# A change to a kernel

A Trainium2 kernel in Tile. Each change is traced through the code before it is run; then its result is given, and at the end why.

## The inputs

From the reference program:

~~~python
D_MODEL = 1024
BATCH = 1
SEQ = 256
DEPTH = 2
N_A_LAYERS = DEPTH // 2
N_B_LAYERS = DEPTH - N_A_LAYERS
LRU_WIDTH = 1280
LRU_BLOCK = 256
LRU_HEADS = LRU_WIDTH // LRU_BLOCK
CONV_WIDTH = 4
LRU_C = 8.0
N_HEADS = 8
N_KV_HEADS = 4
HEAD_DIM = 128
KV_GROUP = N_HEADS // N_KV_HEADS
MOBA_BLOCK = 256
MOBA_TOPK = 3
Q_CHUNK = 16
REL_BUCKETS = 32
REL_MAX_DIST = 128
D_FF = -(-8 * D_MODEL // (3 * 256)) * 256
RMS_EPS = 1e-6
NEG_INF = -1e30
PLE_DIM = 256
D_MIX = D_MODEL
MLA_HEADS = 8
MLA_NOPE = 64
MLA_ROPE = 32
MLA_V = 64
Q_LORA = 256
KV_LORA = 128
DIL_HEADS = 8
DIL_HEAD_DIM = 64
DIL_CONFIGS = ((128, 1), (512, 4), (2048, 16))
D_FF_2 = 2816
MACARON = 0.5
ROPE_THETA = 10000.0
EPS = 1e-6
Q_BLOCK = 128
NEG = -1e30
N_NORMS = 8
MLA_WIDTH = MLA_HEADS * MLA_V
DIL_WIDTH = DIL_HEADS * DIL_HEAD_DIM
N_IN = Q_LORA + KV_LORA + MLA_ROPE + 3 * DIL_WIDTH
_drawn_inputs = setup_inputs
def setup_inputs(seed=0):
    out = dict(first_inputs(seed))
    for name, value in second_inputs(seed + 1).items():
        if name != "x":
            out[name + "_2"] = value
    return out
def setup_inputs(seed=0):
    import zlib
    import numpy as np
    out = dict(_drawn_inputs(seed))
    spreads = {}
    factors = {'norm_mix': 8.0,
     'norm_ffn': 6.23,
     'lru_b_gates': 8.0,
     'kv_mod_b': 3.214,
     'kv_norm': 8.0,
     'rel_bias': 3.537,
     'q_norm_2': 8.0,
     'kv_norm_2': 4.403,
     'group_out_norm_2': 3.312}
    for name, (base, spread) in spreads.items():
        noise = np.random.default_rng([zlib.crc32(name.encode()), seed]).standard_normal(out[name].shape)
        drawn = base * np.exp(spread * noise) if base else spread * noise
        out[name] = __import__('jax').numpy.asarray(drawn.astype(out[name].dtype))
    for name, factor in factors.items():
        out[name] = (out[name] * factor).astype(out[name].dtype)
    return out
~~~

## The kernel

This version passes the check below. Parts that the changes do not touch are left out, as marked.

~~~python
import math
from bisect import insort
from contextlib import ExitStack
import numpy as np
import concourse.bass as bass
import concourse.bacc as bacc
import concourse.tile as tile
from concourse import mybir
from concourse.bass_utils import run_bass_kernel_spmd
FT = mybir.dt.float32
FR = mybir.dt.float32r
I32 = mybir.dt.int32
AF = mybir.ActivationFunctionType
OP = mybir.AluOpType
AX = mybir.AxisListType
P = 128
T = 256
D = 1024
KD = 8
# ... lines 20 to 23 left out
CH = 16
EPS = 1e-6
MASKED = -1e30
GRP = 6
def rows(a, k, cols):
    return a[k * P:(k + 1) * P, cols]
def span(n):
    return slice(n * P, (n + 1) * P)
class Phase:
    def __init__(self, kind, order, src, nk):
        self.kind, self.order, self.src, self.nk = kind, order, src, nk
        self.base = None
def dense(nu, nk, src, first=GRP):
# ... lines 37 to 41 left out
    return dense(nu, nk, src, first=0)
def moving(nk, src, units=1, width=4):
    return Phase("V", [(n * width + u, k) for n in range(units) for k in range(nk) for u in range(width)], src, nk)
# ... lines 45 to 65 left out
def gate_up(g, u, i):
    def src(a, n, k):
        j, c = divmod(n, 8)
        m = j * 4 + c % (4 if j < 5 else 2)
        return rows(a[u if c >= (4 if j < 5 else 2) else g][i], k, span(m))
    return moving(KD, src, 11)
def plan():
    ph = {}
    ph["lx"] = Phase("T", [(u, k) for k in range(4) for u in range(KL)]
                     + [(u, k) for v in range(0, KL, 2) for k in range(4, KD) for u in (v, v + 1)],
                     lambda a, u, k: rows(a["lru_w_in"][0], k, span(KL + u)), KD)
    ph["lg"] = Phase("T", [(h * 4 + u, k) for h in range(5) for u in range(4) for k in range(2)],
                     lambda a, n, k: rows(a["lru_w_gates"][0, n // 4], k, span(n % 4)), 2)
# ... lines 79 to 90 stand in the diff
        ph[f"b{l}gu0"] = gate_up("ffn_gate_2", "ffn_up_2", (l, 0))
        ph[f"b{l}dn0"] = moving(KF, lambda a, u, k, l=l: rows(a["ffn_down_2"][l, 0], k, span(u)), 1, 8)
        ph[f"b{l}vd"] = moving(KD, lambda a, u, k, l=l: rows(a["w_in_2"][l], k, slice(C2 + 1024 + u * P, C2 + 1152 + u * P)))
        ph[f"b{l}za"] = dense(6, KD, lambda a, u, k, l=l: rows(a["w_in_2"][l], k, z_cols(u)))
        ph[f"b{l}zb"] = inner(6, KD, lambda a, u, k, l=l: rows(a["w_in_2"][l], k, z_cols(6 + u)))
        ph[f"b{l}kn"] = inner(4, 1, lambda a, u, k, l=l: rows(a["w_kv_up_2"][l], k, kn_cols(u)))
        ph[f"b{l}vm"] = moving(1, lambda a, u, k, l=l: rows(a["w_kv_up_2"][l], k, v_cols(u)))
        ph[f"b{l}q"] = inner(8, 2, lambda a, u, k, l=l: rows(a["w_q_up_2"][l], k, q_cols(u)))
        ph[f"b{l}o"] = moving(8, lambda a, u, k, l=l: rows(a["w_out_2"][l], (k + 4) % 8, span(u)), 1, 8)
        ph[f"b{l}gu1"] = gate_up("ffn_gate_2", "ffn_up_2", (l, 1))
# ... lines 101 to 111 left out
def stream(a):
    out = np.zeros((NCH, P, CH, P), np.float32)
    for p in PLAN.values():
        for j, (u, k) in enumerate(p.order):
            c, b = divmod(p.base + j, CH)
            out[c, :, b, :] = p.src(a, u, k)
    return out.reshape(NCH, P, CH * P)
MODS = [("m", 0, 1), ("m", 0, 0), ("m", 0, 2), ("m", 0, 4), ("m", 0, 3), ("m", 0, 5),
        ("kv", 0, 0), ("kv", 0, 1),
        ("m", 1, 1), ("m", 1, 0), ("m", 1, 2), ("m", 1, 4), ("m", 1, 3), ("m", 1, 5)]
# ... lines 122 to 130 stand in the diff
def mod_stream(a):
    out = []
    for v, i in MOD_PART:
        kind, l, j = MODS[v]
# ... lines 135 to 142 stand in the diff
    return np.ascontiguousarray(np.concatenate(out))
def vec_list(a):
    return [("nm", a["norm_mix"]), ("nf", a["norm_ffn"]), ("kn", a["kv_norm"]), ("fn", a["final_norm"]),
            ("cw", a["lru_conv_w"]), ("cb", a["lru_conv_b"]), ("bg", a["lru_b_gates"]), ("lam", a["lru_lambda"]),
            ("c", a["c"]), ("mb", a["mod_b"]), ("kmb", a["kv_mod_b"]), ("ng", a["norm_gains_2"]),
            ("qn", a["q_norm_2"]), ("kvn", a["kv_norm_2"]), ("go", a["group_out_norm_2"])]
VEC_SIZES = [("nm", 16), ("nf", 16), ("kn", 8), ("fn", 8), ("cw", 40), ("cb", 10), ("bg", 20), ("lam", 10),
             ("c", 8), ("mb", 96), ("kmb", 16), ("ng", 128), ("qn", 4), ("kvn", 2), ("go", 16), ("cst", 16)]
# ... lines 151 to 198 left out
        self.real = None
        self.users = 0
        self.free_at = 0.0
class View:
    def __init__(self, mem, base, dims, off, part, dtype, chain):
        self.mem, self.base, self.dims, self.off = mem, base, dims, off
        self.part, self.dtype, self.chain = part, dtype, chain
# ... lines 206 to 210 left out
        part, off, dims = self.part, self.off, []
# ... lines 212 to 228 left out
    def bitcast(self, dt):
        return View(self.mem, self.base, self.dims, self.off, self.part, dt, self.chain + [("bitcast", dt)])
    def split(self, n):
        (size, st), = self.dims
        return View(self.mem, self.base, [(size // n, st * n), (n, st)], self.off, self.part, self.dtype,
                    self.chain + [("split", n)])
# ... lines 235 to 238 left out
    def flat(self):
        n = self.dims[0][0] * self.dims[1][0]
        return View(self.mem, self.base, [(n, 1)], self.off, self.part, self.dtype, self.chain + [("flat", None)])
    def to_broadcast(self, shape):
        v = View(self.mem, self.base, self.dims, self.off, self.part, self.dtype, self.chain + [("bc", shape)])
        v.dims = [(n, st if st and m == n else (st if m == n else 0)) for (m, st), n in zip(self.dims, shape[1:])]
        return v
    def region(self):
        return self.part[0], self.part[1], self.off, self.off + sum((n - 1) * st for n, st in self.dims) + 1
    def real(self):
        a = self.base(self.mem)
        for kind, x in self.chain:
            if kind == "idx":
                a = a[x]
            elif kind == "bitcast":
                a = a.bitcast(x)
            elif kind == "split":
                a = a.rearrange("p (a b) -> p a b", b=x)
            elif kind == "split_last":
                a = a.rearrange("p a (b c) -> p a b c", c=x)
            elif kind == "flat":
                a = a.rearrange("p a b -> p (a b)")
            else:
                a = a.to_broadcast(x)
        return a
# ... lines 264 to 283 left out
class Recorder:
# ... lines 285 to 294 left out
    def fixed(self, real, shape, dtype):
        m = Mem()
        m.real = real
        return self.view(m, lambda mem: mem.real, shape, dtype)
# ... lines 299 to 317 left out
    def add(self, eng, fn, writes, reads, cost, lat, after=None):
        o = Op()
        o.eng, o.fn, o.cost, o.lat = eng, fn, cost, lat
        o.seq, o.first, o.lead, o.table = len(self.ops), False, 1e9, None
# ... lines 322 to 349 left out
    def latest(self):
# ... lines 351 to 356 left out
        for o in reversed(self.ops):
            end = big
            for s in o.succ:
                lag = 0.0 if s.eng == o.eng == "tensor" else o.lat
                end = min(end, s.late - lag)
            for m in o.mems:
                f = first.get((m.tag, m.seq + len(self.slots[m.tag]) - 1))
                if f is not None and f.seq > o.seq:
                    end = min(end, f.late - o.lat)
            if o.eng == "tensor":
                if nxt is not None:
                    end = min(end, nxt.late)
                nxt = o
            o.late = -1e6 if o.first else end - o.cost
    def order(self):
# ... lines 372 to 378 left out
        pending = engines
# ... lines 380 to 392 left out
        def start_of(o, e):
# ... lines 394 to 402 left out
            for tag, ms in need.items():
                slots = self.slots[tag]
                _, done, first = self.count[tag]
# ... lines 406 to 411 left out
        total = len(self.ops)
# ... lines 413 to 416 left out
        table = {"exp", "sigmoid", "sqrt", "sin"}
        while total:
            best = None
            for e, lst in pending.items():
                tmin, cand = None, []
                for o in lst[:48]:
                    if o.late > reached + (min(lead, o.lead) if lead < 1e6 else lead):
                        continue
# ... lines 425 to 432 stand in the diff
                if tmin is None:
                    continue
                for t, o in cand:
                    if t <= tmin + 0.05:
                        break
                if best is None or t < best[0]:
                    best = (t, e, o)
            if best is None and lead < 1e6:
                lead = 1e9
                continue
            lead = self.LEAD
            if best is None:
# ... lines 445 to 455 stand in the diff
                o.end = t + clock.take(t, o.cost)
            free[e] = o.end
            if e == "tensor":
                reached = max(reached, o.late)
            if o.epoch is not None:
                left[o.epoch] -= 1
                now[2] = max(now[2], o.end + o.lat)
                while now[0] < len(self.epochs) and left[now[0]] == 0:
                    for tag, make in self.late_slots if now[0] == 0 else ():
                        self.slots[tag].append((now[2], len(self.slots[tag]) + 100, make))
# ... lines 466 to 492 left out
    def keep_busy(self, out, clock, a, b):
        bank = [s for s in self.slots["bank"] if s[0] <= a]
# ... lines 495 to 509 left out
TABLE_LOAD = 1.28
# ... lines 511 to 537 left out
class Engine:
    def __init__(self, rec, name):
        self.rec, self.name = rec, name
    def __getattr__(self, method):
        rec, name = self.rec, self.name
        def call(*args, after=None, slow=0.0, share=1, lead=1e9, **kw):
# ... lines 544 to 547 left out
            if method == "dma_start":
# ... lines 549 to 552 left out
                cost, lat = (0.1, 3.0) if name == "scalar" else (0.1 + n * 4 / 355e3, 2.5)
                lat += slow
            else:
                cost, lat = cost_of(name, method, out, reads, kw)
                cost /= share
            def fn():
                real = lambda v: v.real() if isinstance(v, View) else v
# ... lines 560 to 574 left out
class Halved:
# ... lines 576 to 578 left out
        return self.t[:, t, part, k * P:(k + 1) * P]
    def moved(self, k, part):
        return self.t[:, :, part, k * P:(k + 1) * P]
    def shape(self, ps):
# ... lines 583 to 588 stand in the diff
    def run(self, stop=None):
        with ExitStack() as ctx:
            self.memory(ctx)
# ... lines 592 to 596 left out
    def memory(self, ctx):
        tc, rec = self.tc, self.nc
        self.keep = ctx.enter_context(tc.tile_pool(name="keep", bufs=1))
        psum = ctx.enter_context(tc.tile_pool(name="psum", bufs=1, space=bass.MemoryType.PSUM))
        dram = ctx.enter_context(tc.tile_pool(name="dram", bufs=1, space=bass.MemoryType.DRAM))
        for tag, n, shape, dt, reserve in (("raw", 4, [P, CH * P], FT, None), ("whi", 5, [P, CH * P // 2], FR, None),
                                           ("wlo", 5, [P, CH * P // 2], FR, None), ("xhl", 1, [P, 2, 2, D], FR, None),
                                           ("sm", 32, [P, KL], FT, 2), ("n", 11, [P, 512], FT, 2),
                                           ("rb", 1, [P, T], FT, None), ("acc", 4, [P, T], FT, None),
                                           ("macc", 3, [P, D], FT, None)):
            rec.slot_tag(tag, [self.keep.tile(shape, dt, name=f"{tag}{i}") for i in range(n)], reserve)
# ... lines 608 to 613 stand in the diff
        self.opened = e
        pools, tc = self.pools, self.tc
        if e:
            self.part.close()
        self.part = pools.enter_context(ExitStack())
        pool = self.part.enter_context(tc.tile_pool(name=f"part{e}", bufs=1))
        for i, (m, shape, dt) in enumerate(self.nc.epochs[e]):
            m.real = pool.tile(shape, dt, name=f"part{e}_{i}")
    def const(self, shape, name, dt=FT):
        return self.nc.fixed(self.keep.tile(shape, dt, name=name), shape, dt)
# ... lines 624 to 627 left out
    def bank(self):
        return self.nc.slot("bank", [P, 512], FT)
    def tmp(self):
        return self.wide(T)
    def wide(self, n=512):
        return self.nc.slot("n", [P, 512], FT)[:, :n]
    def row(self):
        return self.nc.slot("macc", [P, D], FT)
# ... lines 636 to 641 left out
    def vec(self, name, i, n=1):
        o = VOFF[name] + i
        return self.vecs[:, o:o + n]
    def xn(self, t, h):
        return self.x[:, t, h * 512:(h + 1) * 512]
    def later(self, d, fn, mem=None, t=None, ks=()):
        self.pending.append((self.pe + d, fn, mem, t, ks))
    def run_due(self):
        due = [p for p in self.pending if p[0] <= self.pe]
        self.pending = [p for p in self.pending if p[0] > self.pe]
        for p in due:
            p[1]()
# ... lines 654 to 656 left out
        self.pending = [p for p in self.pending if not hit(p)]
# ... lines 658 to 673 left out
    def split(self, c):
        nc = self.nc
        while self.n_split <= min(c, 2 * NCH - 1):
            i = self.n_split
            self.prefetch(i // 2)
            n = CH * P // 2
            r = self.raw[i // 2][:, (i % 2) * n:(i % 2 + 1) * n]
            h, l = nc.slot("whi", [P, n], FR), nc.slot("wlo", [P, n], FR)
            step = n // 2 if self.fine else n
            for a in range(0, n, step):
                b = slice(a, a + step)
                nc.scalar.activation(h[:, b], r[:, b], AF.Copy)
                nc.vector.tensor_sub(l[:, b], r[:, b], h[:, b].bitcast(FT))
            self.w[i] = (h, l)
            self.n_split += 1
# ... lines 689 to 694 left out
    def mod(self, kind, l, j):
        v = MODS.index((kind, l, j))
        while any(w == v for w, _ in JOBS[self.n_job:]) or (self.job is not None and JOBS[self.n_job - 1][0] == v):
            for _ in self.job or self.start_job():
                pass
            self.job = None
        return self.mod_rows[v] if v in MOD_ROW else self.mods[:, v * 8:(v + 1) * 8]
    def start_job(self):
        v, i = JOBS[self.n_job]
# ... lines 704 to 710 stand in the diff
        self.nc.sync.dma_start(r, self.ins["wm"][MOD_PART[v, i] + part], slow=slow)
        return r
    def mod_col(self, v):
        nc = self.nc
        m = self.small(KD)
        for part in range(4):
            raw = self.mod_raw(v, 0, part, 0.0)
            for s in range(2):
                k = part * 2 + s
                w = raw[:, s * D:(s + 1) * D]
                nc.vector.tensor_tensor_reduce(w, w, self.crow, 1.0, 0.0, op0=OP.mult, op1=OP.add,
                                               accum_out=m[:, k:k + 1])
# ... lines 723 to 760 stand in the diff
            self.nc.tensor.matmul(ps[32 * s:32 * s + 32], self.cs[:, k:k + 1].to_broadcast([P, 32]),
                                  raw[:, s * 512:(s + 1) * 512], start=(part == 0), stop=(part == 1))
    def mod_pe(self, v, i):
# ... lines 764 to 785 stand in the diff
        m = self.small(4)
        nc.vector.tensor_reduce(m, pt.split(P)[:, :, ::32], axis=AX.X, op=OP.add)
        self.mod_done(v, m, 4 * i, 4)
    def mod_done(self, v, sums, o, n):
        nc = self.nc
        kind, l, j = MODS[v]
        b = self.vec("kmb", j * 8 + o, n) if kind == "kv" else self.vec("mb", l * 48 + j * 8 + o, n)
        m = self.mods[:, v * 8 + o:v * 8 + o + n]
        nc.vector.tensor_add(m, sums, b)
# ... lines 795 to 800 stand in the diff
        return g
    def mm3(self, ps, w, x, k, start, stop, shared=False):
        (wh, wl), mm = w, self.nc.tensor.matmul
        ps = x.shape(ps)
        kw = {"skip_group_check": True} if shared else {}
        mm(ps, wh, x.moved(k, 0), start=start, stop=False, **kw)
        mm(ps, wh, x.moved(k, 1), start=False, stop=False, **kw)
        mm(ps, wl, x.moved(k, 0), start=False, stop=stop, **kw)
        self.pe += 0.36
        self.run_due()
    def units(self, name, x, evict, each=1):
        for _ in self.steps(name, x, evict, each=each):
# ... lines 813 to 819 stand in the diff
            if u not in ps:
                b = u - u % each
                first = b not in ps
                ps[u] = self.bank() if first else ps[b][:, T:]
                seen[u] = 0
# ... lines 825 to 833 stand in the diff
        nk = p.nk
        cut = 0 if tail is None else nk - tail
        order = [(k, t, h) for k in range(cut) for t in range(2) for h in range(halves)]
        order += [(k, t, h) for t in range(2) for h in range(halves) for k in range(cut, nk)]
        ps, w = {}, {}
        mm = self.nc.tensor.matmul
        for k, t, h in order:
            if (k, h) not in w:
                w[k, h] = self.block(p.base + ((unit * nk + k) * halves + h) * 4, 4)
            if (t, h) not in ps:
                ps[t, h] = self.bank()
# ... lines 845 to 847 left out
            mm(o, x.held(at(k), t, 0), wl, start=False, stop=False)
            mm(o, x.held(at(k), t, 1), wh, start=False, stop=(k == nk - 1))
            self.pe += 0.68
            if k == nk - 1:
                evict(t, h, o)
            self.run_due()
    def turned(self, t, src, outs, k0=0):
        self.spread(t, self.transposed(src), outs, k0)
    def transposed(self, src):
        xt = self.bank()[:, :src.shape[1]]
        for j in range(src.shape[1] // P):
            self.nc.tensor.transpose(xt[:, j * P:(j + 1) * P], src[:, j * P:(j + 1) * P], self.ident)
        return xt
    def spread(self, t, xt, outs, k0, by_scalar=False):
        nc = self.nc
        n = xt.shape[1] // P
        for dst, g, sh in outs:
            u = xt[:, :n * P]
            bc = lambda c: c[:, k0:k0 + n, None].to_broadcast([P, n, P])
            if by_scalar:
                v = self.wide(n * P)
                for j in range(n):
                    a = slice(j * P, (j + 1) * P)
                    nc.scalar.activation(v[:, a], u[:, a], AF.Identity, scale=g[:, k0 + j:k0 + j + 1],
                                         bias=sh[:, k0 + j:k0 + j + 1])
                u, g, sh = v, None, None
            if g is not None:
                v = self.wide(n * P)
                nc.vector.tensor_mul(v.split(P), u.split(P), bc(g))
                u = v
            if sh is not None:
                nc.vector.tensor_add(u.split(P), u.split(P), bc(sh))
            hi, lo = (dst.t[:, t, i, k0 * P:(k0 + n) * P] for i in range(2))
            nc.scalar.activation(hi, u, AF.Copy)
            nc.vector.tensor_sub(lo, u, hi.bitcast(FT))
    def turn_x(self, t, srcs, outs, d):
        def go():
            for h in range(2):
                self.turned(t, srcs[h], outs, 4 * h)
        for dst, _, _ in outs[:1]:
            self.later(d, go, dst.mem, t, range(KD))
    def sumsq(self, acc, src, first=False):
        nc = self.nc
        if first:
            nc.scalar.activation(acc, src, AF.Square)
        else:
            s = self.tmp()
            nc.scalar.activation(s, src, AF.Square)
            nc.vector.tensor_add(acc, acc, s)
    def squares(self, n):
        acc = (self.acc_tile(), self.acc_tile()) if n > 1 else (self.acc_tile(),)
        def add(k, src):
            if k == n - 1:
                self.sumsq(acc[-1], src, True)
            else:
                self.sumsq(acc[0], src, k == 0)
# ... lines 904 to 907 left out
        ps = self.bank()
        m = self.small(2 * n)
        first = None
        for i, (acc, f) in enumerate(accs):
# ... lines 912 to 917 left out
        for i, (acc, f) in enumerate(accs):
# ... lines 919 to 929 left out
    def rstd(self, ss, f, eps=EPS):
        nc = self.nc
        c, m, r = self.small(1), self.small(1), self.small(1)
        if isinstance(eps, View):
            nc.vector.scalar_tensor_tensor(c, ss[:, 0:1], f, eps, op0=OP.mult, op1=OP.add)
        else:
            nc.vector.tensor_scalar(c, ss[:, 0:1], f, eps, op0=OP.mult, op1=OP.add)
        nc.vector.scalar_tensor_tensor(m, ss[:, 1:2], f, c, op0=OP.mult, op1=OP.add)
        nc.gpsimd.tensor_tensor(r, m, self.mhalf[:, :1], op=OP.pow)
        return r, m
    def square(self, src, ss, h):
        self.nc.scalar.activation(self.wide(src.shape[1]), src, AF.Square, accum_out=ss[:, h:h + 1])
# ... lines 942 to 949 left out
    def add_gated(self, g, then):
        nc = self.nc
        ss = {}
        def evict(t, h, ps):
            v = self.wide()
            nc.vector.tensor_mul(v, ps, g[:, h * 512:(h + 1) * 512])
            nc.vector.tensor_add(self.xn(t, h), self.xn(t, h), v)
            if h == 0:
                ss[t] = self.small(2)
            self.square(self.xn(t, h), ss[t], h)
            if h == 1:
                then(t, ss[t])
        return evict
    def add_normed(self, g, f, then, eps=None):
        nc = self.nc
        ss, held = {}, {}
        def evict(t, h, ps):
            if h == 0:
                ss[t], held[t] = self.small(2), []
            self.square(ps, ss[t], h)
            v = self.wide()
            nc.vector.tensor_mul(v, ps, g[:, h * 512:(h + 1) * 512])
            held[t].append(v)
            if h == 1:
                self.add_scaled(t, held[t], self.rstd(ss[t], f, eps[t] if eps else EPS)[0], then)
        return evict
    def add_scaled(self, t, v, r, then):
        s2 = self.small(2)
        for i in range(2):
            self.nc.vector.scalar_tensor_tensor(self.xn(t, i), v[i], r, self.xn(t, i), op0=OP.mult, op1=OP.add)
            self.square(self.xn(t, i), s2, i)
        then(t, s2)
    def modulate(self, outs, d=3.4):
        def then(t, ss):
            r = self.rstd(ss, 1.0 / D)[0]
            srcs = []
            for h in range(2):
                v = self.wide()
                self.nc.vector.tensor_scalar(v, self.xn(t, h), r, None, op0=OP.mult)
                srcs.append(v)
            self.turn_x(t, srcs, outs, d)
        return then
    def gained(self, outs, d=3.6):
        self.r, self.mean = {}, {}
        r, mean = self.r, self.mean
        def then(t, ss):
            r[t], mean[t] = self.rstd(ss, 1.0 / D)
            self.turn_x(t, [self.xn(t, 0), self.xn(t, 1)], outs, d)
        return then
    def body(self):
        nc, ins = self.nc, self.ins
        self.raw, self.w = {}, {}
        self.n_raw = self.n_split = self.n_job = 0
# ... lines 1003 to 1009 stand in the diff
        self.x = self.const([P, 2, D], "x")
        for t in range(2):
            nc.scalar.dma_start(self.x[:, t], ins["x"][t], slow=3.0)
        self.ident = self.const([P, P], "ident")
        nc.gpsimd.dma_start(self.ident, ins["ident"])
        self.ones = self.const([P, P], "ones")
        nc.vector.memset(self.ones, 1.0).first = True
        self.halves = self.const([P, P], "halves")
        nc.vector.memset(self.halves, 0.5)
        nc.idle = lambda bank: self.nc0.tensor.matmul(bank[:, :P], self.ones.real(), self.ones.real(), start=True,
# ... lines 1020 to 1022 left out
        self.mods = self.const([P, 8 * NMOD], "mods")
        self.cs = self.const([P, 8], "cs")
# ... lines 1025 to 1030 left out
        nc.scalar.activation(th, c, AF.Tanh, scale=0.5)
        nc.vector.scalar_tensor_tensor(out, th, 1.0, c, op0=OP.add, op1=OP.mult)
        nc.vector.tensor_scalar(out, out, 0.5, None, op0=OP.mult)
    def block1(self):
# ... lines 1035 to 1038 left out
        through = [b.flat()[:, :CH * P] for b in self.lru_tiles]
# ... lines 1040 to 1045 left out
        for t in range(2):
            ss = self.small(2)
            for i in range(2):
                self.square(self.xn(t, i), ss, i)
            r = self.rstd(ss, 1.0 / D)[0]
            for i in range(2):
                v = self.wide()
                nc.vector.tensor_scalar(v, self.xn(t, i), r, None, op0=OP.mult)
                xt[t, i] = self.transposed(v)
        g, sh = (self.mods[:, v * 8:(v + 1) * 8] for v in range(2))
        def ready(i):
# ... lines 1057 to 1063 stand in the diff
            raw = [self.mod_raw(v, 1, part, 0.0, through[2 * v + part]) for part in range(2)]
            for part in range(2):
                self.later(3.0 + 4 * v + 2 * part, lambda ps=ps, raw=raw[part], part=part: self.mod_products(ps, raw, part))
            self.later(5.1 + 4 * v, lambda v=v, ps=ps: self.mod_sums(v, 1, ps))
        self.prefetch(3)
        self.later(13.9, lambda: ready(1), h.mem, None, range(4, KD))
# ... lines 1070 to 1079 left out
        nc.scalar.activation(z, z, AF.Exp, scale=-1.0)
# ... lines 1081 to 1096 left out
    def lru(self, h):
        nc = self.nc
        sp4, nsp8 = self.decay()
        xc, tt, ig, q = self.lru_tiles
# ... lines 1101 to 1137 left out
        for u in self.steps("ly", h, gelu):
            if u == 0:
                nc.scalar.activation(tt, tt, AF.Sqrt, scale=0.25)
            i = u
            nc.vector.tensor_mul(ig[:, i], ig[:, i], tt[:, i])
            hs = self.tmp()
            nc.vector.tensor_tensor_scan(hs, q[:, i], ig[:, i], 0.0, op0=OP.mult, op1=OP.add)
            y = self.tmp()
            nc.vector.tensor_mul(y, hs, zs[:, i])
            self.hilo(yh[:, i], y)
# ... lines 1148 to 1156 stand in the diff
        hid = Halved(self.tl([2, 2, FF], FR))
        gg = {}
        def put(j, t, v, n):
            self.later(1.3, lambda: self.turned(t, v, [(hid, None, None)], 4 * j), hid.mem, t, range(4 * j, 4 * j + n))
        def evict(unit):
            j, up = divmod(unit, 2)
            col = lambda t: r[t] if r else None
# ... lines 1164 to 1194 left out
    def ffn1(self, l, h):
# ... lines 1196 to 1202 left out
        if l == 0:
            self.moba_memory()
            then = self.modulate([(h, self.mod("kv", 0, 1), self.mod("kv", 0, 0)),
                                  (self.hq, self.mod("m", 1, 1), self.mod("m", 1, 0))], 9.5)
            out = h, self.hq
        else:
# ... lines 1209 to 1211 left out
            def then(t, ss):
                r = self.rstd(ss, 1.0 / D)[0]
                s2 = self.small(2)
                for i in range(2):
                    nc.vector.scalar_tensor_tensor(self.xn(t, i), self.xn(t, i), r, fn[:, i * 512:(i + 1) * 512],
                                                   op0=OP.mult, op1=OP.mult)
                    self.square(self.xn(t, i), s2, i)
                after(t, s2)
# ... lines 1220 to 1223 left out
        ps = self.bank()
# ... lines 1225 to 1252 left out
    def relative_bias(self):
        nc, ins = self.nc, self.ins
        m, rel = self.row(), self.small(8)[:33]
        oh, row = m[:33, :384], m[:8, 512:896]
# ... lines 1257 to 1259 left out
        ps = self.bank()
        nc.tensor.matmul(ps[:8, :384], rel, oh, start=True, stop=True)
        nc.scalar.activation(row, ps[:8, :384], AF.Copy)
        self.rows = nc.fixed(self.scr, [8, 384], FT)
        nc.gpsimd.dma_start(self.rows, row)
    def bias_tiles(self):
        nc = self.nc
        flip = self.wide(P)
        nc.gpsimd.dma_start(flip, self.ins["flip"], lead=25.0)
        for pair in range(4):
            b = self.wide()
            for i in range(2):
                src = bass.AP(tensor=self.scr.tensor, offset=self.scr.offset + (2 * pair + i) * 384, ap=[[1, P], [1, T]])
                dst = b[:, i * T:(i + 1) * T]
                nc.add("gpsimd", lambda dst=dst, src=src: self.nc0.gpsimd.dma_start(dst.real(), src), [dst], [self.rows],
                       0.5, 2.2).lead = 25.0
            ps = self.bank()
            nc.tensor.matmul(ps, flip, b, start=True, stop=True)
# ... lines 1278 to 1284 stand in the diff
        self.bias, self.kT, self.vn, self.qT = self.tl([8, T]), self.tl([4, T]), self.tl([2, 512]), self.tl([8, T])
        self.hq, self.oh = Halved(self.tl([2, 2, D], FR)), self.tl([KD, 2 * T], FR)
    def moba(self, hk, hq):
        nc = self.nc
        bias, kT, vn, qT, oh = self.bias, self.kT, self.vn, self.qT, self.oh
        self.bias_tiles()
        self.embed(1)
        def keep(dst):
            return lambda u, ps: nc.scalar.activation(dst[:, u], ps, AF.Copy)
        self.natural("kv", hk, lambda t, h, ps: keep(vn)(t, ps), tail=None)
        self.units("kk", hk, keep(kT))
        def head(u):
            g = u // 2
            ps = []
            def o(v, w):
                ps.append(self.bank())
                self.weighted((ps[0][:, :T], v, w))
            yield from self.attention(qT[:, u], kT[:, g], lambda s: vn[:, s, g * P:(g + 1) * P],
                                      (bias[:, u, P:], bias[:, u]), P ** -0.5, o)
            t = self.tmp()
            nc.vector.tensor_copy(t, ps[0][:, :T])
            self.hilo(oh[:, u], t)
        self.pipeline(head(u) for u in self.steps("aq", hq, keep(qT)))
        gate = self.mod("m", 1, 2)
# ... lines 1309 to 1314 stand in the diff
        for g in gens:
            if g is not None:
                live.append(g)
            live = [x for x in live if next(x, self) is not self]
        while live:
            live = [x for x in live if next(x, self) is not self]
    def rope_tables(self):
        nc, ins = self.nc, self.ins
# ... lines 1323 to 1327 left out
        nc.gpsimd.dma_start(pi, bass.AP(tensor=pos.tensor, offset=pos.offset, ap=[[0, P], [1, T]]))
        nc.vector.tensor_copy(pf, pi)
        cst = lambda i: self.vec("cst", i)
        magic = 12582912.0
        two_pi = 2.0 * math.pi
        parts = []
# ... lines 1334 to 1366 left out
    def ffn2(self, l, i, h):
# ... lines 1368 to 1378 left out
        then = self.gained([(h, self.gain(l, 6 if i else 2), None)])
# ... lines 1380 to 1404 left out
        for t, parts in enumerate(((0,), (1, 2))):
# ... lines 1406 to 1414 left out
    def mixer(self, l, h):
# ... lines 1416 to 1444 left out
        def z(u, ps):
# ... lines 1446 to 1456 left out
            if i < 4:
                if i % 2 == 0:
                    held[i] = ps
                else:
                    dst = (qd, kd)[i // 2]
# ... lines 1462 to 1494 left out
        def heads(i, j):
# ... lines 1496 to 1500 left out
            if j == 3:
                for t in range(2):
                    o, ss, m, r = om[i][:, :, t], self.small(1), self.small(1), self.small(1)
# ... lines 1504 to 1535 left out
        then = self.gained([(hn, self.gain(l, 4), None)])
# ... lines 1537 to 1539 left out
    def embed(self, l):
        nc = self.nc
        ph = Tall(nc.slot("wlo", [P, CH * P // 2], FR).split(2 * T))
        for k in range(2):
            v = self.tmp()
            nc.gpsimd.dma_start(v, self.ins["pt"][:, l * 2 + k], lead=40.0)
            self.hilo(ph.t[:, k], v)
        def evict(t, i, ps):
            v = self.wide()
            nc.scalar.activation(v, ps, AF.Copy, scale=0.5)
            if (l, t) not in self.embedded:
                self.embedded[l, t] = nc.fixed(self.pls[2 * l + t], [P, D], FT)
            nc.gpsimd.dma_start(self.embedded[l, t][:, i * 512:(i + 1) * 512], v)
        self.natural(f"b{l}pl", ph, evict, halves=2)
    def ple(self, l, h):
        nc = self.nc
        r = self.r
        pl = [self.row() for _ in range(2)]
# ... lines 1558 to 1561 left out
        hr, ss = {}, {}
        hn = None if l else self.xhl()
        after = None if l else self.gained([(hn, self.gain(1, 0), None)])
        def gate(i):
            def evict(t, _, ps):
                if i == 0:
                    hr[t], ss[t] = self.small(1), self.small(2)
                    nc.vector.tensor_scalar(hr[t], r[t], 0.5, None, op0=OP.mult)
                th, u = self.wide(), pl[t][:, half(i)]
                nc.scalar.activation(th, ps, AF.Tanh, scale=hr[t])
                nc.vector.scalar_tensor_tensor(u, th, 1.0, u, op0=OP.add, op1=OP.mult)
                self.square(u, ss[t], i)
                nc.vector.tensor_mul(u, u, grow[:, half(i)])
                if i == 0:
                    return
                rt = self.rstd(ss[t], 1.0 / D)[0]
                if l == 0:
                    self.add_scaled(t, [pl[t][:, half(0)], u], rt, after)
                    return
                for j in range(2):
                    nc.vector.scalar_tensor_tensor(self.xn(t, j), pl[t][:, half(j)], rt, self.xn(t, j), op0=OP.mult,
                                                   op1=OP.add)
                    nc.sync.dma_start(self.out[t * P:(t + 1) * P, half(j)], self.xn(t, j))
            return evict
        for i in range(2):
            self.natural(f"b{l}pg", h, gate(i), unit=i, tail=None)
# ... lines 1588 to 1594 stand in the diff
    return {
        "ws": stream(a),
        "wm": mod_stream(a),
        "vec": np.ascontiguousarray(np.concatenate(cols, axis=1)),
        "x": np.ascontiguousarray(a["x"][0].reshape(2, P, D)),
        "pt": np.ascontiguousarray(a["p_2"][:, 0].transpose(0, 2, 1).reshape(4, P, T).transpose(1, 0, 2)),
        "pos": np.ascontiguousarray(a["positions_2"].reshape(1, T)),
        "rel": np.concatenate([a["rel_bias"].T, np.full((1, 8), MASKED, np.float32)]),
        "onehot": onehot_rows(),
        "masks": masks(),
        "ident": np.eye(P, dtype=np.float32),
# ... lines 1606 to 1612 stand in the diff
    a = {k: np.asarray(v) for k, v in inputs.items()}
    nc = bacc.Bacc("TRN2", target_bir_lowering=False, num_devices=1)
    data = {f"in_{k}_dram": v for k, v in arrays(a).items()}
    ins = {k: nc.dram_tensor(f"in_{k}_dram", s, I32 if k == "pos" else FT, kind="ExternalInput").ap()
           for k, s in IN_SHAPES.items()}
    out = nc.dram_tensor("out_0_dram", OUT_SHAPE, FT, kind="ExternalOutput").ap()
    with tile.TileContext(nc) as tc:
        Program(tc, ins, out).run()
    r = run_bass_kernel_spmd(nc, [data], core_ids=[0])
    return np.ascontiguousarray(r.results[0]["out_0_dram"].reshape(1, T, D))
~~~

## The check

Each version is built for the chip and then run in the instruction-level simulator with its race detector on. The run must end, and the outputs must be finite and agree with the reference within bounds. A version can fail by a data race, a semaphore race, a deadlock, NaN or inf, wrong values, a read of memory that it has not written, or a refusal by the build. The simulator fills memory that was never written with NaN and refuses most reads of bytes that still belong to an earlier tile. Tile gives a tile its slot at its first write; tiles of one tag take their slots in the order in which the code first writes them, while other ready work may be reordered; a deadlock over slots is found when the kernel is built.

## Change 1, to the kernel above

~~~diff
--- before.py
+++ after.py
@@ -79,12 +79,13 @@
     ph["ly"] = inner(KL, KD, lambda a, u, k: rows(a["lru_w_in"][0], k, span(u)))
     ph["lo"] = moving(KL, lambda a, u, k: rows(a["lru_w_out"][0], k, span(u)), 1, 8)
     for l in range(2):
-        ph[f"b{l}pl"] = moving(2, lambda a, u, k, l=l: rows(a["w_ple_2"][l], k, span(u)), 1, 8)
         if l == 1:
+            ph["b1pl"] = moving(2, lambda a, u, k: rows(a["w_ple_2"][1], k, span(u)), 1, 8)
             ph["kv"] = moving(KD, lambda a, u, k: rows(a["w_kv"], k, span(4 + u)))
             ph["kk"] = dense(4, KD, lambda a, u, k: rows(a["w_kv"], k, span(u)))
             ph["aq"] = dense(KD, KD, lambda a, u, k: rows(a["attn_w_q"][0], k, span(u)))
             ph["ao"] = moving(KD, lambda a, u, k: rows(a["attn_w_o"][0], k, span(u)), 1, 8)
+            ph["b0pl"] = moving(2, lambda a, u, k: rows(a["w_ple_2"][0], k, span(u)), 1, 8)
         ph[f"gu{l}"] = gate_up("ffn_w_gate", "ffn_w_up", l)
         ph[f"dn{l}"] = moving(KF, lambda a, u, k, l=l: rows(a["ffn_w_down"][l], k, span(u)), 1, 8)
     for l in range(2):
@@ -122,9 +123,9 @@
 NMOD = len(MODS)
 MOD_PE = (0, 1, 2, 3, 4)
 MOD_ROW = (2, 5, 10, 13)
-JOBS = [(0, 0), (1, 0), (0, 1), (1, 1), (2, 0), (2, 1), (3, 0), (3, 1), (4, 0), (4, 1)]
+JOBS = [(0, 0), (1, 0), (0, 1), (1, 1), (3, 0), (4, 0), (3, 1), (4, 1), (2, 0), (2, 1)]
 JOBS += [(v, 0) for v in (6, 7, 8, 9, 5, 10, 11, 12, 13)]
-JOB_AT = [0, 0, 0, 0, 5, 5, 5, 5, 5, 5, 18, 22, 26, 30, 35, 41, 46, 51, 66]
+JOB_AT = [0, 0, 0, 0, 0, 0, 0, 0, 5, 5, 22, 26, 29, 32, 36, 42, 47, 52, 66]
 MOD_PART = {}
 for _v, _i in JOBS:
     MOD_PART[_v, _i] = sum(2 if v in MOD_PE else 4 for v, i in MOD_PART)
@@ -135,8 +136,6 @@
         w = (a["kv_mod_w"] if kind == "kv" else a["mod_w"][l])[:, j * D:(j + 1) * D]
         if v in MOD_PE:
             w = w[:, i * 512:(i + 1) * 512].reshape(2, 4, P, 512)
-        elif v in MOD_ROW:
-            w = w.reshape(4, 2, P, D)
         else:
             w = w.T.reshape(4, 2, P, D)
         out.append(w.transpose(0, 2, 1, 3).reshape(-1, P, 2 * D))
@@ -425,8 +424,6 @@
                     t = start_of(o, e)
                     if t is None:
                         continue
-                    if o.table and not o.table & table:
-                        t += TABLE_LOAD
                     cand.append((t, o))
                     if tmin is None or t < tmin:
                         tmin = t
@@ -445,11 +442,12 @@
                 raise RuntimeError("no instruction can go: " + str({e: [(o.seq, [m.tag for m in o.mems if m.real is None]) for o in l[:3]]
                                                                     for e, l in pending.items() if l}))
             t, e, o = best
+            total -= 1
+            pending[e].remove(o)
+            load = TABLE_LOAD if o.table and not o.table & table else 0.0
+            o.start, o.end = t, t + load + o.cost
             if o.table:
                 table = table & o.table or set(o.table)
-            total -= 1
-            pending[e].remove(o)
-            o.start, o.end = t, t + o.cost
             if e == "tensor":
                 if self.idle and free[e] and t - free[e] > 1.0:
                     self.keep_busy(out, clock, free[e], t - 0.5)
@@ -583,6 +581,7 @@
         return ps.split(P)
 class Program:
     TAIL = 5
+    BORDER = 8.0
     def __init__(self, tc, ins, out):
         self.tc, self.nc0, self.ins, self.out = tc, tc.nc, ins, out
         self.nc = Recorder(tc.nc)
@@ -608,6 +607,7 @@
         rec.slot_tag("bank", [psum.tile([P, 512], FT, name=f"bank{i}") for i in range(8)], 1)
         self.scr = dram.tile([8, 384], FT, name="scr")
         self.pls = dram.tile([4, P, D], FT, name="pls")
+        self.modr = dram.tile([4, D], FT, name="modr")
     def enter(self, e):
         if e <= self.opened:
             return
@@ -704,7 +704,7 @@
         self.n_job += 1
         if v in MOD_PE:
             return self.mod_pe(v, i)
-        return self.mod_row(v) if v in MOD_ROW else self.mod_col(v)
+        return self.mod_col(v)
     def mod_raw(self, v, i, part, slow, r=None):
         if r is None:
             r = self.nc.slot("raw", [P, CH * P], FT)
@@ -723,38 +723,6 @@
             if part < 3:
                 yield
         self.mod_done(v, m, 0, KD)
-    def mod_row(self, v):
-        nc = self.nc
-        acc = self.row()
-        bias = None
-        for part in range(4):
-            raw = self.mod_raw(v, 0, part, 0.0)
-            if part == 3:
-                bias = [self.mod_bias(v, h) for h in range(2)]
-            for s in range(2):
-                k = part * 2 + s
-                w, col = raw[:, s * D:(s + 1) * D], self.cs[:, k:k + 1]
-                if k == 0:
-                    nc.vector.tensor_scalar(acc, w, col, None, op0=OP.mult)
-                else:
-                    nc.vector.scalar_tensor_tensor(acc, w, col, acc, op0=OP.mult, op1=OP.add)
-            if part < 3:
-                yield
-        for h in range(2):
-            self.row_sum(v, h, acc[:, h * 512:(h + 1) * 512], self.ones if MODS[v][2] == 2 else self.halves, acc,
-                         bias[h])
-    def mod_bias(self, v, h):
-        b = self.wide()
-        i = 9 + MOD_ROW.index(v)
-        self.nc.sync.dma_start(b[:1], self.ins["rows"][i:i + 1, h * 512:(h + 1) * 512])
-        return b
-    def row_sum(self, v, h, acc, by, out, b):
-        nc = self.nc
-        nc.vector.tensor_add(acc[:1], acc[:1], b[:1])
-        ps = self.bank()
-        nc.tensor.matmul(ps, by, acc, start=True, stop=True)
-        nc.scalar.activation(out[:, h * 512:(h + 1) * 512], ps, AF.Copy)
-        self.mod_rows[v] = out
     def mod_products(self, ps, raw, part):
         for s in range(4):
             k = part * 4 + s
@@ -764,22 +732,15 @@
         ps = self.bank()
         raw = self.mod_raw(v, i, 0, 0.0)
         yield
-        bias = self.mod_bias(v, i) if v in MOD_ROW else None
         last = self.mod_raw(v, i, 1, 0.0)
         self.mod_products(ps, raw, 0)
         yield
         self.mod_products(ps, last, 1)
-        self.mod_sums(v, i, ps, bias)
-    def mod_sums(self, v, i, ps, bias=None):
+        self.mod_sums(v, i, ps)
+    def mod_sums(self, v, i, ps):
         nc = self.nc
         acc = self.wide()
         nc.scalar.activation(acc, ps, AF.Copy)
-        if v in MOD_ROW:
-            if i == 0:
-                self.mod_rows[v] = self.row()
-            self.row_sum(v, i, acc, self.vec("cst", 6 if MODS[v][2] == 2 else 7).to_broadcast([P, P]),
-                         self.mod_rows[v], bias)
-            return
         pt = self.bank()
         for j in range(4):
             nc.tensor.transpose(pt[:, j * P:(j + 1) * P], acc[:, j * P:(j + 1) * P], self.ident)
@@ -795,6 +756,20 @@
         if (kind == "kv" and j == 1) or (kind == "m" and j in (1, 4)):
             g = self.vec("kn", o, n) if kind == "kv" else self.vec("nm" if j == 1 else "nf", l * 8 + o, n)
             nc.vector.scalar_tensor_tensor(m, m, 1.0, g, op0=OP.add, op1=OP.mult)
+        if v in MOD_ROW:
+            if j == 5:
+                nc.vector.tensor_scalar(m, m, 0.5, None, op0=OP.mult)
+            i = MOD_ROW.index(v)
+            if o == 0:
+                self.mod_dram[v] = nc.fixed(self.modr[i], [1, D], FT)
+            dst = bass.AP(tensor=self.modr.tensor, offset=self.modr.offset + i * D + o * P, ap=[[1, P], [P, n]])
+            row = self.mod_dram[v][:, o * P:(o + n) * P]
+            nc.add("gpsimd", lambda: self.nc0.gpsimd.dma_start(dst, m.real()), [row], [m], 0.6, 3.0)
+            if o + n == KD:
+                self.mod_rows[v] = self.row()
+                src = bass.AP(tensor=self.modr.tensor, offset=self.modr.offset + i * D, ap=[[0, P], [1, D]])
+                out = self.mod_rows[v]
+                nc.add("gpsimd", lambda: self.nc0.gpsimd.dma_start(out.real(), src), [out], [self.mod_dram[v]], 0.6, 3.0)
     def fixed_row(self, i):
         g, r = self.row(), self.ins["rows"]
         self.nc.gpsimd.dma_start(g, bass.AP(tensor=r.tensor, offset=r.offset + i * D, ap=[[0, P], [1, D]]))
@@ -813,7 +788,7 @@
             pass
     def steps(self, name, x, evict, at=lambda k, u: k, each=1):
         p = PLAN[name]
-        seen, ps = {}, {}
+        seen, ps, done = {}, {}, []
         for j, (u, k) in enumerate(p.order):
             self.fine = j < (48 if name == "lx" else 32)
             w = self.block(p.base + j)
@@ -825,9 +800,14 @@
             seen[u] += 1
             self.flush(x.mem, at(k, u), None)
             self.mm3(ps[u][:, :T], w, x, at(k, u), seen[u] == 1 and first, seen[u] == p.nk, each > 1)
-            if seen[u] == p.nk:
-                evict(u, ps[u][:, :T])
-                yield u
+            if seen[u] < p.nk:
+                continue
+            done.append(u)
+            if each == 1 or all(seen.get(v, 0) == p.nk for v in range(u - u % each, u - u % each + each)):
+                for v in done:
+                    evict(v, ps[v][:, :T])
+                    yield v
+                done = []
         self.fine = False
     def natural(self, name, x, evict, unit=0, halves=1, tail=0, at=lambda k: k):
         p = PLAN[name]
@@ -1003,7 +983,7 @@
         self.job = None
         self.fine = False
         self.pe, self.pending = 0.0, []
-        self.mod_rows = {}
+        self.mod_rows, self.mod_dram = {}, {}
         self.embedded = {}
         self.vecs = self.const([P, NVEC], "vecs")
         nc.scalar.dma_start(self.vecs, ins["vec"])
@@ -1057,7 +1037,7 @@
             for t in range(2):
                 self.spread(t, xt[t, i], [(h, g, sh)], 4 * i, by_scalar=t == 1)
         ready(0)
-        self.n_job = 4
+        self.n_job = 8
         self.prefetch(1)
         for v in range(2):
             ps = self.bank()
@@ -1148,9 +1128,24 @@
         self.c_row()
         gate = self.mod("m", 0, 2)
         h = self.xhl()
-        then = self.modulate([(h, self.mod("m", 0, 4), self.mod("m", 0, 3))], 8.0)
+        through = [b.flat()[:, :CH * P] for b in (tt, ig, q, xc)]
+        parts = [(v, i, part) for i in range(2) for v in (3, 4) for part in range(2)]
+        raw = {}
+        def load(n):
+            for x in parts[len(raw):n]:
+                raw[x] = self.mod_raw(*x, 0.0, through[len(raw)] if len(raw) < 4 else None)
+        load(4)
+        then = self.modulate([(h, *(self.mods[:, v * 8:(v + 1) * 8] for v in (3, 4)))], self.BORDER)
         self.natural("lo", Tall(yh), self.add_gated(gate, then), halves=2, tail=self.TAIL)
-        self.embed(0)
+        load(8)
+        for i in range(2):
+            for v in (3, 4):
+                ps = self.bank()
+                for part in range(2):
+                    self.mod_products(ps, raw[v, i, part], part)
+                    self.pe += 1.06
+                    self.run_due()
+                self.mod_sums(v, i, ps)
         return h
     def hidden(self, name, h, r=None):
         nc = self.nc
@@ -1278,7 +1273,7 @@
             for i in range(2):
                 nc.scalar.activation(self.bias[:, 2 * pair + i], ps[:, i * T:(i + 1) * T], AF.Copy)
     def c_row(self):
-        self.crow = self.fixed_row(13)
+        self.crow = self.fixed_row(9)
         self.silu(self.crow, self.crow, self.row())
     def moba_memory(self):
         self.epoch()
@@ -1309,6 +1304,7 @@
         h = self.xhl()
         then = self.modulate([(h, self.mod("m", 1, 4), self.mod("m", 1, 3))])
         self.natural("ao", Tall(oh), self.add_gated(gate, then), halves=2, tail=self.TAIL)
+        self.embed(0)
         return h
     def pipeline(self, gens):
         live = []
@@ -1588,7 +1584,7 @@
         return hn
 IN_SHAPES = {"ws": (NCH, P, CH * P), "wm": (4 * NMOD, P, 2 * D), "vec": (P, NVEC), "x": (2, P, D),
              "pt": (P, 4, T), "pos": (1, T), "rel": (33, 8), "onehot": (33, 384), "masks": (P, 2 * T),
-             "ident": (P, P), "flip": (P, P), "rows": (14, D)}
+             "ident": (P, P), "flip": (P, P), "rows": (10, D)}
 OUT_SHAPE = (T, D)
 def arrays(a):
     cols = [v.reshape(-1, P).T for _, v in vec_list(a)] + [const_cols()]
@@ -1606,7 +1602,6 @@
         "flip": np.ascontiguousarray(np.eye(P, dtype=np.float32)[::-1]),
         "rows": np.ascontiguousarray(np.concatenate(
             [a["norm_gains_2"][:, 1::2].reshape(8, D), a["final_norm"].reshape(1, D)]
-            + [a["mod_b"][MODS[v][1]].reshape(6, D)[MODS[v][2]:MODS[v][2] + 1] for v in MOD_ROW]
             + [a["c"].reshape(1, D)])),
     }
 def kernel(**inputs):
~~~

### Trace

1. Hunks in order.
 - `plan`: `b0pl` moves from before `gu0` to after `ao`; `b1pl` stays first for l=1.
 - `JOBS`, `JOB_AT`: jobs for 3 and 4 now precede those for 2; new thresholds.
 - `mod_stream`: the `MOD_ROW` layout goes, and rows 5, 10, 13 use `w.T`.
 - `order`: the table-load cost moves from the start estimate into `o.end`.
 - `BORDER = 8.0`; new DRAM tile `modr` [4, D].
 - `mod_row`, `mod_bias`, `row_sum` are removed; `mod_sums` loses its row branch.
 - `mod_done`: gate columns go to `modr` by DMA and return broadcast into a `macc` row.
 - `steps`: eviction waits for every unit sharing a bank.
 - `body`: `mod_dram`. `block1`: `self.n_job = 8`.
 - `lru`: vectors 3 and 4 are computed after `lo`, through four LRU tiles and four `raw` slots.
 - `c_row`, `IN_SHAPES`, `arrays`: `rows` goes from 14 to 10, with c at index 9.
 - `moba`: `embed(0)` after `ao`.

2. Does the weight stream agree with consumption? The l=1 plan order is `b1pl, kv, kk, aq, ao, b0pl, gu1`. `moba` consumes `embed(1)`, `kv`, `kk`, `aq`, `ao`, then `embed(0)`. `lru` ends with `lo` and `ffn1` starts with `gu0`. These agree.

3. Job tables: 10 + 9 = 19 jobs, and `JOB_AT` has 19 entries. Parts: 10·2 + 9·4 = 56 = 4·14, the first dimension of `wm`. The first `mod_col` job is index 10, at 22. `c_row` runs before `lo`, at block 80 + 40 + 80 = 200, chunk 12.5, so `crow` exists by then. The `rows` array has 8 + 1 + 1 = 10 rows, and index 9 is c. Closed.

4. The DRAM round trip. `ap=[[1, P], [P, n]]` at `i * D + o * P` places partition p of column c at o·128 + c·128 + p, which is the vector order. For v=2, job (2,0) has o=0, n=4 and creates `mod_dram[2]`; job (2,1) has o=4, and o+n=8 issues the read back. For columns o=0, n=8, both happen in one call. Is the read ordered after the writes? It declares `[self.mod_dram[v]]` as read and the writes declare `row`, a slice of the same view; the real APs both name `self.modr.tensor`, which lets Tile place the semaphore. The Trainium skill's DMA page asks for exactly a completion wait between such DMAs. The lambdas capture locals of one `mod_done` call that are not reassigned. The factor 0.5 is applied for j=5 (v=5, 13), as `halves` did. Closed.

5. `macc` has 3 slots. `crow` now lives until column job 13, at 66. The attention gate 10 is last used in `ao`, which ends at block 1016, chunk 63.5. At 66 there remain `crow`, the row for 13 and the final-norm row: three. No printed line shows a fourth.

6. `steps` with `each > 1`: the shared bank is evicted only when both halves reach `p.nk`. `done` keeps completion order and `yield` follows each eviction. With `each == 1` one unit is evicted at once. Nothing is lost.

7. New landing buffers. `through` flattens `tt, ig, q, xc`, each KL·T = 2560 wide, cut to 2048. Their printed readers (among them the scan on `q`, `ig`; the Sqrt on `tt`; the `tensor_mul` on `ig`, `tt`) are recorded earlier, so the DMAs wait for them. The allocation of `yh` is in left-out lines. `load(8)` takes four `raw` slots; each is read by `mod_products` in issue order and can be released. Exact pressure against prefetched chunks depends on left-out code, and no cycle follows from the printed lines.

8. Who writes mods columns 24:40 (v=3, 4)? `self.n_job = 8` skips jobs (3,0), (4,0), (3,1), (4,1). `block1` prints only `for v in range(2)`. The only printed writer is `self.mod_sums(v, i, ps)` in the new loop of `lru`, through `mod_done`. The earlier code used `self.mod("m", 0, 4)` and `self.mod("m", 0, 3)`, which finished those jobs before the closure was made. The new line slices `self.mods` directly and forces nothing. Question: can the deferred reader be recorded before `mod_sums`?

9. The reader is `go` inside `turn_x`, queued by `self.later(d, ...)` with d = `self.BORDER` = 8.0. `run_due` runs every entry with `p[0] <= self.pe`. For `lo`, nk=10, tail=5, halves=2. First come k=0..4 over all t, h. Then t=0,h=0 runs k=5..9, and t=0,h=1 runs k=5..9. At its last trip `self.pe += 0.68` is applied and `evict(0, 1)` calls `then(0, ...)`. Call that time E. The first closure is due at E + 8.0.

10. t=1 still has 2·5 = 10 trips, 6.8 in all. `natural` therefore ends at E + 6.8, where `then(1, ...)` queues the second closure for E + 14.8. The first closure has not fired there, since 6.8 < 8.0.

11. The new loop, first trip i=0, v=3. Part 0: `self.pe += 1.06` gives E + 7.86, nothing due. Part 1: E + 8.92, so `self.run_due()` calls `go` for t=0. Only after that inner loop comes `self.mod_sums(3, 0, ps)`. At this moment no column of v=3 or v=4 has been written.

12. Could `go` touch only already valid columns? `turned(t, srcs[h], outs, 4 * h)` runs for h=0 and 1, and `spread` does `nc.vector.tensor_mul(v.split(P), u.split(P), bc(g))` on g columns 0..7 of v=4 (mods 32:40), then `tensor_add` with v=3 (24:32). All sixteen are unwritten. `by_scalar` is False here. The recorder derives dependencies from record order, so the later writes become write-after-read, not producers. Tile likewise has no earlier writer to wait for. Extra `pe` in left-out lines could only make the closure fire sooner.

13. Middle and last trips: after i=0 v=4 the value is E + 11.04. After i=1 v=3 it is E + 13.16. The last trip reaches E + 14.22, then E + 15.28, which passes 14.8. So t=1 fires inside i=1, v=4, part 1, before `mod_sums(4, 1)`; its g columns 36:40 (v=4, k=4..7) are unwritten too. Both token tiles are affected.

14. What do the bytes hold? `self.mods` is a `const` tile of the `keep` pool, opened first, so no earlier tile owned them. No memset of it is printed. The simulator fills them with NaN. The multiply gives NaN in `h`, which `hilo`-style splitting sends into the `gu0` matmuls and on into x.

15. `order`: charging the load to `o.end` changes only the simulated schedule; the dependencies remain. `embed(0)` writes `pls` before `ple` reads it. Neither adds a fault.

16. Weighing: the modr round trip closes by its declared view; `raw` pressure stays only possible. The early firing of `go` is fixed arithmetic in record order and does not depend on scheduling. The forecast is NaN from the unwritten scale and shift columns of modulation vectors 4 and 3. A report phrased as an unwritten read is the nearest alternative.

Verdict before the run: it produces NaN or inf (chance of passing: 6 in 100).

### Result

The version read memory that it had not written, or went out of bounds.

~~~text
RuntimeError: Attempt to read data for sbuf tensor mods_146 (id: 78) accessed memory that's uninitialized
~~~

## Trying a fix

Steps 8 to 13 found it: mods_146 is `self.mods`, whose columns 24:40 `go` reads while `mod_sums` is unrecorded. The repair needs E + `BORDER` beyond the loop's end at E + 15.28; the new constant's 8.0 is the faulty line.

~~~diff
--- before.py
+++ after.py
@@ -582,5 +582,5 @@
 class Program:
     TAIL = 5
-    BORDER = 8.0
+    BORDER = 18.0
     def __init__(self, tc, ins, out):
         self.tc, self.nc0, self.ins, self.out = tc, tc.nc, ins, out
~~~

The closures become due at E + 18.0 and E + 24.8, after all four `mod_sums` calls, so every scale and shift column has a recorded writer. If gu0 needs `h` sooner, a flush must run them. Four of the eleven `n` slots stay held longer, and the loop itself takes one per sum. The remaining risk is a hidden fault in the `modr` round trip or the LRU landing buffers. Chance of passing: 82 in 100.

The patched version passed the check.

The run confirms that the larger delay suffices in the simulator; the patched version was not run on a chip. The patch cures the fault: both closures now follow all four sums. It gives up turning t=0 inside the new loop. The order still hangs on a count; by the printed lines, dropping that loop's `self.run_due()` or queueing the closures after it would also put both behind the sums; neither was run. That a flush serves gu0 rests on left-out lines.

## Why change 1 failed

A value read through a plain slice has no producer unless its write is recorded first: `add` takes its dependencies in recorded order, by lines that are left out, and Tile follows the order in which the instructions reach it. Before the change, `self.mod("m", 0, 4)` and `self.mod("m", 0, 3)` finished those jobs before the closure existed.

A chip would be harmed (not run): by the code no producer precedes the read, so no semaphore can order it, and stale SBUF bytes would scale the activations.

The trace in hindsight. The real cause was reached, and steps 8 to 11 decided it. The manner of failure was missed. False step: step 14, "The multiply gives NaN in `h`, which `hilo`-style splitting sends into the `gu0` matmuls": the read itself is refused, so no product is formed. Step 16's "The forecast is NaN" falls with it, though that step named the unwritten read as nearest.

Steps 12 and 13 also swap the operands: the new tuple runs over `(3, 4)`, and `MODS[3]` is `("m", 0, 4)`, so g is index 3 (columns 24:32) and the shift is index 4 (32:40); columns 36:40 in step 13 are therefore shift columns, not g columns. All sixteen columns are unwritten when t=0 fires, so the cause does not change.

Step 7's `raw` pressure and step 12's recorder ordering rested on left-out lines. The patched version keeps the step 7 buffers and the `modr` round trip, so its pass settles the doubts about these two for the simulator; it does not test step 12's ordering alone.

To carry over. When a change computes an operand later and replaces a call that forced its computation with a direct slice, check that every reader, deferred ones included, is recorded after the producer; where a count decides that, compare the reader's due count with the count at which the producer is recorded. If the first such read meets bytes nobody wrote, expect this checker in most cases to refuse the read, as it did here, instead of carrying NaN onward.
